# A change to a kernel

A Trainium2 kernel in raw Bass. Each change is traced through the code before it is run; then its result is given, and at the end why.

## The inputs

From the reference program:

~~~python
D_MODEL = 1024
BATCH = 1
SEQ = 256
DEPTH = 2
PLE_DIM = 256
N_EVEN = (DEPTH + 1) // 2
N_ODD = DEPTH // 2
DA_HEADS = 4
DA_HEAD_DIM = 64
DA_V_DIM = 2 * DA_HEAD_DIM
DA_QK_WIDTH = DA_HEADS * 2 * DA_HEAD_DIM
DA_WIDTH = DA_HEADS * DA_V_DIM
ROPE_THETA = 500000.0
ROT_DIM = DA_HEAD_DIM // 4
Q_BLOCK = 128
SC_WIDTH = 512
SC_WIDTH_CONV = 3
EVEN_IN_WIDTH = 3 * DA_QK_WIDTH // 2 * 2 // 2 * 0 + DA_QK_WIDTH * 2 + DA_WIDTH + 3 * SC_WIDTH
GM_WIDTH = D_MODEL
GM_GROUPS = 8
GM_GROUP_CH = GM_WIDTH // GM_GROUPS
GM_CHUNK = 128
D_FF = 2816
N_EXPERTS = 8
TOP_K = 2
MOE_BLOCK = 256
RMS_EPS = 1e-6
LN_EPS = 1e-5
HEAD_DIM = 64
D_MIX = D_MODEL
N_MIXERS = 4
N_GROUP_HEADS = D_MIX // (N_MIXERS * HEAD_DIM)
QB = 128
NEG = -1e30
TINY = 1e-30
BIG = 1e9
SWA_HEADS = N_GROUP_HEADS
SWA_KV_HEADS = 2
SWA_WINDOW = 128
MLA_HEADS = N_GROUP_HEADS
MLA_Q_RANK = 3 * D_MODEL // 16
MLA_KV_RANK = D_MODEL // 8
MLA_NOPE = 64
MLA_ROPE = 32
MLA_V = 64
ROPE_THETA_2 = 10000.0
NSA_CMP_LEN = 32
def setup_inputs(seed=0):
    out = dict(first_inputs(seed))
    for name, value in second_inputs(seed + 1).items():
        if name != "x":
            out[name + "_2"] = value
    return out
def setup_inputs(seed=0):
    import zlib
    import numpy as np
    out = dict(_drawn_inputs(seed))
    spreads = {}
    factors = {'ln_ple': 3.44,
     'c_ln_b': 4.944,
     'norm_mix_g_2': 8.0,
     'norm_mlp_g_2': 4.542,
     'b_ada_2': 2.674,
     'swa_sinks_2': 28.112,
     'mla_q_norm_g_2': 8.0,
     'mla_kv_norm_g_2': 8.0,
     'nsa_cmp_pos_k_2': 8.0,
     'nsa_cmp_pos_v_2': 31.15,
     'nsa_cmp_k_w1_2': 4.334,
     'nsa_cmp_k_w2_2': 4.198,
     'final_norm_g_2': 8.293}
    for name, (base, spread) in spreads.items():
        noise = np.random.default_rng([zlib.crc32(name.encode()), seed]).standard_normal(out[name].shape)
        drawn = base * np.exp(spread * noise) if base else spread * noise
        out[name] = jnp.asarray(drawn.astype(out[name].dtype))
    for name, factor in factors.items():
        out[name] = (out[name] * factor).astype(out[name].dtype)
    return out
~~~

## The kernel

This version passes the check below. Parts that the changes do not touch are left out, as marked.

~~~python
import math
from contextlib import ExitStack
import numpy as np
import concourse.bass as bass
from concourse import mybir
F32 = mybir.dt.float32
F32R = mybir.dt.float32r
I32 = mybir.dt.int32
U32 = mybir.dt.uint32
ALU = mybir.AluOpType
ACT = mybir.ActivationFunctionType
AX = mybir.AxisListType
P = 128
D = 1024
S = 256
KT = D // P
QB = S // P
BANK = 512
SLOT = 2048
HALF = SLOT // 2
RING = 6
# ... lines 22 to 24 left out
NE = 8
# ... lines 26 to 28 left out
NCMP = S // 16 - 1
# ... lines 30 to 42 left out
IN_BANK = (0, 1, 2, 3, 2, 3, 2)
TAIL = 8
# ... lines 45 to 57 left out
B_IN, B_V, B_SMALL, B_CMP, B_OUT, B_MLP = 0, 3, 9, 10, 12, 16
# ... lines 59 to 62 left out
def stream_order():
# ... lines 64 to 66 left out
    for n in range(SLOTS):
        if n in hosts:
            host, first, put = hosts[n], n, 0
        if host is not None:
            l, count = host
# ... lines 72 to 88 left out
def buffers_of_halves():
    moe = range(2 * W_MOE, 2 * W_PLE1)
    buffer = [(m - moe.start) % MOE_PAIRS if m in moe else m % PAIRS for m in range(2 * SLOTS)]
    held, before = {}, []
# ... lines 93 to 97 left out
def reach(done):
    m = done
    while m < 2 * SLOTS and BEFORE[m] < done:
        m += 1
    return m
# ... lines 103 to 132 left out
NORMS = ["mix0", "ffn0", "ple0", "mix1", "ffn1", "ple1", "b0mix", "b0mlp", "b1mix", "b1mlp"]
def attention_groups(block_layer):
# ... lines 135 to 142 stand in the diff
    return 2 * (u % 2) + u // 2 if kind in ("moba", "nsac", "nsas", "nsaw") else u
GROUP_BASE = [0, 4, 16]
# ... lines 145 to 148 left out
def build(nc, a, out):
    stream, consts, pos, c_in_row, lam_in, ln_rows, w_s, sinks, bada_rows, fin_row, x_in = (
        a[n] for n in ("stream", "consts", "pos", "c", "lam", "ln_rows", "w_s", "sinks", "bada_rows", "fin_row", "x"))
    with ExitStack() as ctx:
        def sb(name, shape, dt=F32):
            return ctx.enter_context(nc.sbuf_tensor(name, shape, dt))
        def sem(name):
            return ctx.enter_context(nc.semaphore(name))
        ps = ctx.enter_context(nc.psum_tensor("ps", [P, 8, BANK], F32))
# ... lines 158 to 160 left out
        x_hi = sb("x_hi", [P, KT, S], F32R)
        x_lo = sb("x_lo", [P, KT, S], F32R)
# ... lines 163 to 166 left out
        rows = sb("rows", [P, QB, D])
        ff = sb("ff", [P, 3, BANK])
        arena = sb("arena", [P, 8192])
        grow = sb("grow", [P, 2, D])
# ... lines 171 to 194 left out
        gate = sb("gate", [P, QB, NE + 1])
        most = sb("most", [P, 8])
        most_i = sb("most_i", [P, 1], I32)
        hidc = sb("hidc", [P, 2, 16])
        kcmp = sb("kcmp", [P, 16])
        vcmp = sb("vcmp", [P, 64])
        def col(name, a=0, n=None):
            lo, hi = COLS[name]
            return con[:, lo + a:(lo + a + n if n is not None else hi)]
        ident = col("ident")
        zqk = arena[:, 0:2048].rearrange("p (t s) -> p t s", s=S)
# ... lines 206 to 238 left out
        score = nc.alloc_sbuf_tensor_at("score", [P, 2, 4, S + 1], F32, offset=score_at)
# ... lines 240 to 250 left out
        def bank(b, n=1):
            return ps[:, b:b + n, :].rearrange("p b n -> p (b n)")
# ... lines 253 to 255 left out
        half_done = sem("half_done")
# ... lines 257 to 272 left out
        first_rows = sem("first_rows")
# ... lines 274 to 288 left out
        scores_ready = sem("scores_ready")
        max_ready = sem("max_ready")
# ... lines 291 to 294 left out
        mixed_kept = sem("mixed_kept")
        heads_ready = sem("heads_ready")
        catT_ready = sem("catT_ready")
        catT_hi = sem("catT_hi")
        catT_kept = sem("catT_kept")
# ... lines 300 to 386 left out
        def _(sp):
# ... lines 388 to 404 left out
            for t in range(QB):
                sp.wait_ge(out_ready, t + 1)
                sp.dma_start(out[t * P:(t + 1) * P, :], rows[:, t, :]).then_inc(out_done, 16)
            sp.wait_ge(out_done, 16 * QB)
        @block.tensor
        def _(pe):
            def half_slot(m, shape):
                pe.wait_ge(lo_ready, m + 1)
                return [w.rearrange("p (k n) -> p k n", k=shape) for w in half_buffer(m)]
# ... lines 414 to 418 left out
            def keep_warm(n, b):
                for _ in range(n):
                    pe.matmul(ps[:, b, :], x_hi[:, 6, 0:P], x_lo[:, 4:6, :].rearrange("p a s -> p (a s)"),
                              start=True, stop=True)
            def rowsT(k):
                def turn(t, f):
                    at = ps[:, 4 + f // 2, (f % 2) * S + t * P:(f % 2) * S + (t + 1) * P]
                    c = slice(f * P, (f + 1) * P)
                    return pe.transpose(at, (resid if k == 6 or k in RAW else rows)[:, t, c], ident)
                def scaled(n):
                    if k in RAW:
                        pe.wait_ge(resid_ready, 4 * (k - 1) + 1 + n)
# ... lines 431 to 437 stand in the diff
                scaled(2)
                for f in range(KT):
# ... lines 440 to 456 left out
            def feature_tile(m, b, i):
# ... lines 458 to 462 left out
                last.then_inc(half_done, 1)
# ... lines 464 to 469 left out
            row_end = [None]
            def row_tile(m, lhs, b0, start, stop):
                w = half_slot(m, 1)
                for t in range(QB):
                    row_part(w, t, lhs, b0, start, stop)
                    if t == 1:
                        row_end[0].then_inc(half_done, 1)
            def row_part(w, t, lhs, b0, start, stop):
                for h in range(2):
                    row_end[0] = product(ps[:, b0 + 2 * t + h, :], [v[:, t * P:(t + 1) * P] for v in lhs],
                                            [v[:, 0, h * BANK:(h + 1) * BANK] for v in w], start, stop)
            def last_rows(m, lhs, b0, start):
                w = []
                for t in range(QB):
                    for n in range(len(lhs)):
# ... lines 485 to 487 left out
                        if t == 1:
                            row_end[0].then_inc(half_done, 1)
                    if t == 0:
                        row_end[0].then_inc(first_rows, 1)
            def cat_of_heads(v, k):
                return v[:, k // 2, k % 2 * S:(k % 2 + 1) * S]
            def row_product(n0, b0, branch=False, at_four=None):
                whole = KT - 3 if branch else KT
                for k in range(whole):
                    if k == 4 and at_four is not None:
                        at_four()
                    x_tile(k)
                    lhs = (x_hi[:, k, :], x_lo[:, k, :])
                    if at_four is not None and k < 4:
                        lhs = (cat_of_heads(h_hi, k), cat_of_heads(h_lo, k))
                    row_tile(2 * n0 + k, lhs, b0, k == 0, k == KT - 1)
                if branch:
                    last_rows(2 * n0 + whole, [(x_hi[:, k, :], x_lo[:, k, :]) for k in range(whole, KT)], b0, False)
            def value_rows(n0, b0=4, between=None):
                for k in range(KT):
# ... lines 508 to 514 left out
                    if k % 2:
                        last.then_inc(half_done, 1)
            def cat_transpose(tiles_):
                for t in range(QB):
                    for half in range(tiles_ // 4):
                        for i in range(4):
                            f = 4 * half + i
                            last = pe.transpose(ps[:, 4 + 2 * t + half, i * P:(i + 1) * P],
                                                rows[:, t, f * P:(f + 1) * P], ident)
                        last.then_inc(catT_ready, 1)
            def attention_parts(layer):
                groups = attention_groups(layer)
                base = GROUP_BASE[0 if layer is None else layer + 1]
# ... lines 528 to 538 stand in the diff
                        if kind == "diff":
                            r, h = 64 * (u // 2), 2 * hg + u % 2
                            q, k = zqk[r:r + 64, h, qs], zqk[r:r + 64, 4 + h, 0:kw]
                        elif kind == "swa":
                            r = 64 * (u // 2)
                            q, k = zT[r:r + 64, T_SWAQ + u % 2, qs], zT[r:r + 64, T_SWAK, 0:kw]
                        elif kind == "moba":
                            r = 64 * (u // 2)
                            q, k = zT[r:r + 64, T_MOBQ + u % 2, qs], zT[r:r + 64, T_MOBK + u % 2, 0:kw]
                        elif kind == "mla":
                            q, k = qm[:, u, qs], km[:, u, 0:kw]
                        else:
                            r = 64 * (u // 2)
# ... lines 552 to 559 stand in the diff
                    g = base + i
                    pe.wait_ge(exp_ready, g + 1)
                    pe.wait_ge(probT_kept, g)
                    nkb = 1 if kind == "nsac" else qb + 1
                    kp = NCMP if kind == "nsac" else P
                    for u in range(4):
                        for kb in range(nkb):
                            n = u * nkb + kb
                            last = pe.transpose(ps[0:kp, 4 + n // 4, (n % 4) * P:(n % 4 + 1) * P],
                                                score[:, g % 2, u, kb * P:kb * P + kp], ident)
                    last.then_inc(probT_ready, 1)
                def mix(i):
                    kind, qb, hg = groups[i]
                    g = base + i
                    pe.wait_ge(probT_kept, g + 1)
                    if layer is not None:
                        if i >= 1:
                            pe.wait_ge(mixed_kept, g)
                    elif i >= 2:
                        pe.wait_ge(mixed_kept, g - 1)
                    nkb = 1 if kind == "nsac" else qb + 1
                    kp = NCMP if kind == "nsac" else P
                    vw = P if kind == "diff" else 64
                    for u in range(4):
                        o = head_of(kind, u)
                        for kb in range(nkb):
# ... lines 586 to 596 left out
                            elif kind == "mla":
                                v = vm[:, kb, o * 64:o * 64 + 64]
                            else:
                                v = vcmp[0:kp, :]
                            last = pe.matmul(ps[:, mix_bank(layer, g), o * vw:(o + 1) * vw],
                                             probT[0:kp, g % 2, u * nkb + kb, :], v,
# ... lines 603 to 619 stand in the diff
                for s, b in enumerate(banks):
                    for i in range(2):
                        feature_tile(2 * (n + s) + i, b, i)
            def down(n, j, ready, first, final):
# ... lines 624 to 662 left out
            scores, transposes, mix = attention_parts(None)
# ... lines 664 to 681 left out
            pe.wait_ge(catT_kept, 2)
            row_product(W_OUT0, 4, branch=True, at_four=lambda: pe.wait_ge(conv_ready, 1))
            rowsT(1)
            swiglu(W_FFN0)
            def ple(layer, n0):
                row_product(n0, 0)
                pe.wait_ge(ple_split, layer + 1)
# ... lines 689 to 911 left out
            for l in range(2):
# ... lines 913 to 944 left out
                def mla_queries():
# ... lines 946 to 953 left out
                    last.then_inc(half_done, 1)
# ... lines 955 to 962 left out
                def mla_values():
# ... lines 964 to 969 left out
                    last.then_inc(half_done, 1)
# ... lines 971 to 979 left out
                def compress(which, h):
# ... lines 981 to 988 left out
                    last.then_inc(half_done, 1)
# ... lines 990 to 1001 left out
                dense = [(lambda: in_tile(4, (0,)), lambda: in_tile(4, (1,))),
# ... lines 1003 to 1005 left out
                         (mla_values, lambda: compress(0, 0)),
# ... lines 1007 to 1013 stand in the diff
                for i, (first, second) in enumerate(dense):
                    first()
                    if i == 1:
                        pe.wait_ge(projT_kept, job0 + 5)
# ... lines 1018 to 1034 stand in the diff
                    return step0 + j + 1
                n = n0 + B_MLP
# ... lines 1037 to 1044 left out
        def _(dve):
# ... lines 1046 to 1051 left out
            def fold(slot):
                l, q = slot // ADA_SLOTS, PLACE["ada", slot]
                dve.wait_ge(landed[q % RING], 16 * (q // RING + 1))
                for h in range(2):
                    i = 2 * (slot % ADA_SLOTS) + h
                    src = ring[:, q % RING, h * HALF:(h + 1) * HALF]
# ... lines 1058 to 1073 left out
            def split_to(m_end):
                for m in range(split_at[0], min(m_end, split_end[0])):
                    if m % 2 == 0:
                        for slot in ada_before(m // 2):
                            fold(slot)
                    dve.wait_ge(hi_ready, m + 1)
                    a = m % 2 * HALF
                    hi, lo = half_buffer(m)
                    q = PLACE["work", m // 2]
                    dve.tensor_tensor(lo, ring[:, q % RING, a:a + HALF], hi.bitcast(F32), ALU.subtract)\
                        .then_inc(lo_ready, 1)
                    split_at[0] = m + 1
            def slots_done(n):
                split_to(reach(2 * n))
                dve.wait_ge(half_done, 2 * n)
# ... lines 1089 to 1092 left out
            def root(src, n, scale, eps):
                dve.tensor_scalar(stat[:, 0:n], src, scale, eps, ALU.mult, ALU.add).then_inc(root_asked, 1)
# ... lines 1095 to 1124 left out
            def scale(k, t):
# ... lines 1126 to 1129 left out
                else:
                    r = stat[:, 2 * t + 1:2 * t + 2] if k == 6 else stat[:, t:t + 1]
                    src, dst = (rows, resid) if k == 6 else (resid, rows)
# ... lines 1133 to 1140 left out
                    for c in [slice(0, D)] if t == 0 else [slice(0, BANK), slice(BANK, D)]:
                        dve.tensor_scalar(dst[:, t, c], src[:, t, c], r, None, ALU.mult).then_inc(rows_scaled, 1)
            def norm(k, gain, shift=None, next_half=None, before=None, between=None, early=False):
# ... lines 1144 to 1166 left out
                for f in range(KT):
                    for ahead_ in turns.get(f, ()):
                        modulate(ahead_)
                    dve.wait_ge(normed_hi, KT * NORM_AT[k] + (f + 1 if shift is not None else f // 2 * 2 + 2))
                    hi = x_hi[:, f, :].bitcast(F32)
                    if shift is not None:
# ... lines 1173 to 1176 left out
                        ins = dve.tensor_tensor(x_lo[:, f, :], xT[:, f, :], hi, ALU.subtract)
                    else:
                        ins = dve.scalar_tensor_tensor(out=x_lo[:, f, :], in0=ps[:, 4 + f // 2, (f % 2) * S:(f % 2 + 1) * S],
                                                       scalar=gain[:, f:f + 1], in1=hi, op0=ALU.mult, op1=ALU.subtract)
                    ins.then_inc(normed, 1)
# ... lines 1182 to 1188 stand in the diff
                    if t == 0:
# ... lines 1190 to 1196 stand in the diff
                    soon = gate is None or first_half
                    if t == 0:
                        dve.tensor_tensor(resid[:, t, :], resid[:, t, :], src, ALU.add).then_inc(resid_ready, 2)
                        if first_half:
                            split_to(2 * end + first_half)
                    if t == (0 if soon else 1) and k not in RAW:
                        ask_root(k, 0)
                    if t == 1:
                        for h in range(2):
                            c = slice(h * BANK, (h + 1) * BANK)
                            dve.tensor_tensor(resid[:, t, c], resid[:, t, c], src[:, c], ALU.add)\
                                .then_inc(resid_ready, 1)
                if k not in RAW:
                    scale(k, 0)
# ... lines 1211 to 1213 left out
            def attention_parts(layer):
                groups = attention_groups(layer)
                base = GROUP_BASE[0 if layer is None else layer + 1]
                def soften(i):
# ... lines 1218 to 1224 stand in the diff
                        dve.wait_ge(probT_ready, g - 1)
                    if kind == "swa":
                        dve.tensor_copy(score[:, g % 2, :, kw:kw + 1].rearrange("p u o -> p (u o)"),
                                        nsink[:, layer, :])
                    if kind in ("diff", "mla"):
                        table = col("causal", qb * S, kw)
                    else:
                        table = {"swa": col("window", qb * S, kw), "nsac": col("nsac", qb * NCMP, NCMP)}\
                            .get(kind, col("alibi", qb * S, kw))
                    for u in range(4):
                        o = head_of(kind, u)
                        slope = SLOPES[{"swa": 0, "moba": 2}.get(kind, 1) + 3 * o]
                        scale = {"mla": 96.0 ** -0.5, "diff": 0.125}.get(kind, slope)
                        start = -GUARD
                        if kind == "swa":
                            start = nsink[:, layer, o:o + 1]
                        dve.tensor_tensor_reduce(out=sc[:, u, :], in0=src[:, u, :], in1=table, scale=-scale,
                                                 scalar=start, op0=ALU.add, op1=ALU.min,
                                                 accum_out=soft[:, g % 4, 0, u:u + 1]).then_inc(max_ready, 1)
                def finish(i):
                    kind, qb, hg = groups[i]
                    g = base + i
# ... lines 1247 to 1251 left out
                    src = ps[:, mix_bank(layer, g), 0:4 * w].rearrange("p (u n) -> p u n", u=4)
# ... lines 1253 to 1261 left out
                    if kind.startswith("nsa"):
                        b = "csw".index(kind[3])
                        if (kind, qb) == ("nsas", 0):
                            dve.wait_ge(gates_ready, layer + 1)
# ... lines 1266 to 1276 left out
                                link(ins)
                    else:
# ... lines 1279 to 1292 stand in the diff
            hids = [0]
            def hidden(j, ready, done, paired):
# ... lines 1295 to 1306 left out
            def keep_heads(gain):
                for t in range(QB):
                    dve.wait_ge(catT_hi, t + 1)
                    hi, lo = (v[:, :, :].rearrange("p a (b s) -> p (a b) s", b=2)[:, :, t * P:(t + 1) * P]
                              for v in (h_hi, h_lo))
                    dve.scalar_tensor_tensor(out=lo, in0=ps[:, 4 + 2 * t, :].rearrange("p (f s) -> p f s", f=4),
                                             scalar=gain, in1=hi.bitcast(F32), op0=ALU.mult, op1=ALU.subtract)\
                        .then_inc(catT_kept, 1)
            def keep_gated(t):
                for half in range(2):
                    dve.wait_ge(catT_hi, 2 + 2 * t + half + 1)
                    at = slice(None), slice(4 * half, 4 * half + 4), slice(t * P, (t + 1) * P)
                    dve.tensor_tensor(x_lo[at], ps[:, 2 * t + half, :].rearrange("p (f s) -> p f s", f=4),
                                      x_hi[at].bitcast(F32), ALU.subtract).then_inc(catT_kept, 1)
            def keep_cat(count, before, gain=None):
                for n in range(count):
                    dve.wait_ge(catT_hi, before + n + 1)
                    t, h = (n, 0) if count == 2 else (n // 2, n % 2)
                    at = slice(None), slice(4 * h, 4 * h + 4), slice(t * P, (t + 1) * P)
                    src = ps[:, 4 + 2 * t + h, :].rearrange("p (f s) -> p f s", f=4)
                    hi = x_hi[at].bitcast(F32)
                    if gain is None:
                        ins = dve.tensor_tensor(x_lo[at], src, hi, ALU.subtract)
                    else:
# ... lines 1331 to 1336 stand in the diff
                dve.tensor_tensor(ada[:, c], ada_sums[:, c], col("bada", 32 * l + 16 * i, 16), ALU.add)\
                    .then_inc(ada_taken, 1)
# ... lines 1339 to 1389 left out
            def table(v):
# ... lines 1391 to 1711 left out
            for l in range(2):
# ... lines 1713 to 1773 left out
                def rope_queries():
                    dve.wait_ge(mlarot_ready, 2 * l + 2)
                    tmp = scratch[:, 0:4 * S].rearrange("p (h s) -> p h s", h=4)
                    link(dve.tensor_tensor(tmp, bank(2, 2).rearrange("p (h s) -> p h s", h=4), rep(sm, 4), ALU.mult))
# ... lines 1778 to 1784 stand in the diff
                    split_to(reach(h0 + STEP_HALVES[i][0]))
                    if i >= 1:
                        finish(i - 1)
                    soften(i + 1)
# ... lines 1789 to 1800 stand in the diff
                    hidden(j, lambda j: base + j + 1, n0 + B_MLP + mlp_up(j) + 1, False)
                if l == 1:
                    dve.wait_ge(fin_in, 32)
                add_branch(8 + 2 * l, n0 + B_ALL, grow[:, 1, :])
# ... lines 1805 to 1807 left out
        def _(act):
# ... lines 1809 to 1814 left out
            def split_to(m_end):
                for m in range(split_at[0], min(m_end, split_end[0])):
                    q, a = PLACE["work", m // 2], m % 2 * HALF
                    act.wait_ge(landed[q % RING], 16 * (q // RING + 1))
                    if BEFORE[m] >= 0:
                        act.wait_ge(half_done, BEFORE[m] + 1)
                    act.activation(half_buffer(m)[0], ring[:, q % RING, a:a + HALF], ACT.Copy).then_inc(hi_ready, 1)
                    split_at[0] = m + 1
            def slots_done(n):
                split_to(reach(2 * n))
                act.wait_ge(half_done, 2 * n)
            def square(src, junk, n):
                act.activation(junk, src, ACT.Square, accum_out=stat[:, n:n + 1]).then_inc(squared, 1)
# ... lines 1828 to 1890 left out
            def keep_tiles(dst, count, n0, first=0):
                for s in range(first, count):
                    slots_done(n0 + s + 1)
                    act.activation(dst[:, 2 * s:2 * s + 2, :].rearrange("p a s -> p (a s)"),
                                   ps[:, s % 4, :], ACT.Copy).then_inc(projT_kept, 1)
            def keep_input(n0, s):
                slots_done(n0 + IN_AT[s] + 1)
                src = ps[:, IN_BANK[s], :].rearrange("p (a s) -> p a s", a=2)
# ... lines 1899 to 1911 left out
            def attention_parts(layer):
                groups = attention_groups(layer)
                base = GROUP_BASE[0 if layer is None else layer + 1]
                def exps(i):
                    kind, qb, hg = groups[i]
                    g = base + i
                    kw = NCMP if kind == "nsac" else P * (qb + 1) + (kind == "swa")
                    for u in range(4):
                        o = head_of(kind, u)
                        sc = score[:, g % 2, u, 0:kw]
                        act.wait_ge(max_ready, 4 * g + u + 1)
                        ins = act.activation(sc, sc, ACT.Exp, bias=soft[:, g % 4, 0, u:u + 1], scale=-1.0,
                                             accum_out=soft[:, g % 4, 1, o:o + 1])
                    ins.then_inc(exp_ready, 1)
                def keep(i):
                    kind, qb, hg = groups[i]
                    g = base + i
                    nkb = 1 if kind == "nsac" else qb + 1
                    kp = NCMP if kind == "nsac" else P
                    act.wait_ge(probT_ready, g + 1)
                    if i >= 2:
                        act.wait_ge(mixed_ready, g - 1)
# ... lines 1934 to 1945 stand in the diff
                    act.activation(h_hi[:, :, :].rearrange("p a (b s) -> p (a b) s", b=2)[:, :, t * P:(t + 1) * P],
                                   ps[:, 4 + 2 * t, :].rearrange("p (f s) -> p f s", f=4),
                                   ACT.Copy, scale=gain).then_inc(catT_hi, 1)
            def keep_cat(count, before, gain=None):
                for n in range(count):
                    act.wait_ge(catT_ready, before + n + 1)
                    t, half = (n, 0) if count == 2 else (n // 2, n % 2)
# ... lines 1953 to 1958 stand in the diff
                    .then_inc(act_ready, 1)
# ... lines 1960 to 1968 left out
            act.activation(v1.rearrange("p b n -> p (b n)"), bank(0, 2), ACT.Copy).then_inc(vrows_kept, 1)
# ... lines 1970 to 1974 left out
            exps, keep = attention_parts(None)
# ... lines 1976 to 2001 left out
            def ple(layer):
                slots_done((W_PLE0, W_PLE1)[layer] + 4)
                roots_of((2, 5)[layer])
                for b in range(4):
                    act.activation(rows[:, b // 2, (b % 2) * BANK:(b % 2 + 1) * BANK], ps[:, b, :], ACT.Sigmoid,
                                   scale=stat[:, b // 2:b // 2 + 1]).then_inc(ple_gated, 1)
# ... lines 2008 to 2020 left out
            def gelu(dst, b0, t):
                for half in range(2):
                    act.activation(dst[:, t, half * BANK:(half + 1) * BANK], ps[:, b0 + 2 * t + half, :], ACT.Gelu,
                                   scale=stat[:, t:t + 1]).then_inc(gelu_done, 1)
# ... lines 2025 to 2150 left out
            for l in range(2):
# ... lines 2152 to 2161 left out
                act.activation(v2.rearrange("p b n -> p (b n)"), bank(4, 2), ACT.Copy).then_inc(vrows_kept, 1)
# ... lines 2163 to 2169 left out
                def keep_queries():
                    act.wait_ge(half_done, h0 + 2 * B_SMALL + 1)
                    act.activation(qm.rearrange("p h s -> p (h s)"), bank(2, 2), ACT.Copy).then_inc(mlaheads_kept, 1)
# ... lines 2173 to 2176 left out
                def keep_values():
                    act.wait_ge(half_done, h0 + 2 * B_SMALL + 2)
                    act.activation(vm.rearrange("p b n -> p (b n)"), bank(2), ACT.Copy).then_inc(mlaheads_kept, 1)
                def activate_blocks():
                    act.wait_ge(half_done, h0 + 2 * B_OUT)
                    act.activation(hidr[0:NCMP].rearrange("p v n -> p (v n)"), ps[0:NCMP, 7, 0:2 * P],
                                   ACT.Gelu_apprx_tanh).then_inc(cmpact_ready, 1)
                def keep_columns():
                    act.wait_ge(cmpT_ready, l + 1)
                    act.activation(hidc[:, :, 0:NCMP], ps[:, 7, 0:32].rearrange("p (v n) -> p v n", v=2)[:, :, 0:NCMP],
                                   ACT.Copy).then_inc(cmpact_ready, 1)
                def keep_blocks():
                    act.wait_ge(cmp_ready, l + 1)
                    link(act.activation(kcmp[:, 0:NCMP], ps[:, 7, 32:32 + NCMP], ACT.Copy))
                    act.activation(vcmp[0:NCMP, :], ps[0:NCMP, 7, 64:128], ACT.Copy).then_inc(cmp_kept, 1)
# ... lines 2192 to 2198 stand in the diff
                    if i in after_first:
                        after_first[i]()
                    keep(i)
                    split_to(reach(h0 + STEP_HALVES[i][1]))
                    if i < 2:
                        exps(i + 1)
                    if i in after_second:
# ... lines 2206 to 2214 stand in the diff
                    act.dma_start(ln_g, fin_row[1].partition_broadcast(P)).then_inc(fin_in, 16)
                if l == 0:
# ... lines 2217 to 2226 left out
        def _(pool):
# ... lines 2228 to 2245 left out
            pool.affine_select(out=ws, in_=ws, pattern=[[0, 8], [1, P]], compare_op=ALU.is_ge, fill=0.0,
                               base=0, channel_multiplier=-1).then_inc(ws_masked, 1)
# ... lines 2248 to 2251 left out
            pool.wait_ge(mixed_kept, GROUP_BASE[1] + 12)
# ... lines 2253 to 2261 left out
def row_slots(w):
    return [row_tiles(w[j:j + 256], 2) for j in range(0, w.shape[0], 256)]
# ... lines 2264 to 2275 left out
        both = np.concatenate([w[:, 256 * j:256 * (j + 1)] for w in (w1, w3)], 1)
        out.append([row_tiles(both[0:512], 4), row_tiles(both[512:1024], 4)])
    return out
def lay_out(i):
    f = np.float32
    slots = []
# ... lines 2282 to 2304 left out
    for l in range(2):
# ... lines 2306 to 2311 left out
        at = 0
# ... lines 2313 to 2323 left out
        tiles = tile_slots(np.concatenate(cols, 1))
# ... lines 2325 to 2333 left out
            small[:, 1024 + 128 * h:1024 + 128 * h + 64] = ukv[:, h, 0:64]
        small[:, 1536:1792] = ukv[:, :, 64:128].reshape(128, 256)
# ... lines 2336 to 2342 stand in the diff
                slots.append(a[j])
            if j >= 1:
                slots.append(b[j - 1])
    assert len(slots) == SLOTS, (len(slots), SLOTS)
# ... lines 2347 to 2367 left out
    for n, (kind, first) in enumerate((("swa", 0), ("nsas", 1), ("moba", 2))):
# ... lines 2369 to 2442 left out
~~~

## The check

Each version is built for the chip and then run in the instruction-level simulator with its race detector on. The run must end, and the outputs must be finite and agree with the reference within bounds. A version can fail by a data race, a semaphore race, a deadlock, NaN or inf, wrong values, a read of memory that it has not written, or a refusal by the build. The simulator fills memory that was never written with NaN and refuses most reads of bytes that still belong to an earlier tile.

## Change 1, to the kernel above

~~~diff
--- before.py
+++ after.py
@@ -135,8 +135,9 @@
     if block_layer is None:
         return [("diff", qb, hg) for hg in range(2) for qb in range(QB)]
     return [(kind, qb, 0) for kind in ("swa", "moba", "nsas", "nsaw", "mla", "nsac") for qb in range(QB)]
-def score_bank(block_layer, g, i):
-    return 0 if block_layer is None or i <= TAIL else 2 * (g % 2)
+def score_bank(block_layer, i):
+    return 0 if block_layer is None or i < TAIL else 2
+OUT_TILES = (0, 1, 6, 7, 2, 3, 4, 5)
 def mix_bank(block_layer, g):
     return 6 + g % 2 if block_layer is None else 6
 def head_of(kind, u):
@@ -431,7 +432,7 @@
                     else:
                         pe.wait_ge(rows_scaled, SCALED_AT[k] + n)
                 if k in (1, 4, 6, 7, 9):
-                    keep_warm(18, 2)
+                    keep_warm(18, 6 if k in (7, 9) else 2)
                 scaled(1)
                 for f in range(4):
                     turn(0, f)
@@ -528,11 +529,9 @@
                 def scores(i):
                     kind, qb, hg = groups[i]
                     g = base + i
-                    b = score_bank(layer, g, i)
-                    if i >= 1 and (layer is None or i <= TAIL):
+                    b = score_bank(layer, i)
+                    if i >= 1 and (layer is None or i not in (TAIL, TAIL + 2, TAIL + 3)):
                         pe.wait_ge(max_ready, 4 * g)
-                    elif i >= 2:
-                        pe.wait_ge(max_ready, 4 * (g - 1))
                     kw = NCMP if kind == "nsac" else P * (qb + 1)
                     qs = slice(qb * P, (qb + 1) * P)
                     for u in range(4):
@@ -552,8 +551,11 @@
                             q = zT[r:r + 64, T_NSAQ + u % 2, qs]
                             k = {"nsac": kcmp[r:r + 64, 0:NCMP], "nsas": zT[r:r + 64, T_KS, 0:kw],
                                  "nsaw": zT[r:r + 64, T_KW, 0:kw]}[kind]
-                        last = pe.matmul(ps[:, b + u // 2, (u % 2) * S:(u % 2) * S + kw], q, k,
-                                         start=True, stop=True)
+                        at = ps[:, b + u // 2, (u % 2) * S:(u % 2) * S + kw]
+                        if kind == "nsac":
+                            c = S * qb + 64 * u
+                            at = ps[:, 7, c:c + kw]
+                        last = pe.matmul(at, q, k, start=True, stop=True)
                     last.then_inc(scores_ready, 1)
                 def transposes(i):
                     kind, qb, hg = groups[i]
@@ -603,17 +605,6 @@
                                              start=kb == 0, stop=kb == nkb - 1)
                     last.then_inc(mixed_ready, 1)
                 return scores, transposes, mix
-            def attention_rest(parts, first, count, warm=0):
-                scores, transposes, mix = parts
-                for i in range(first, count):
-                    if i + 2 < count:
-                        scores(i + 2)
-                    keep_warm(warm, 7)
-                    transposes(i)
-                    if i > first:
-                        mix(i - 1)
-                    keep_warm(warm, 7)
-                mix(count - 1)
             def up(n, banks, j, ready):
                 if j >= 2:
                     pe.wait_ge(hid_ready, ready(j - 2))
@@ -1007,7 +998,24 @@
                          (mla_rotations, lambda: compress(0, 1)),
                          (lambda: compress(1, 0), lambda: compress(1, 1)),
                          (compressed_columns, compressed_heads)]
-                parts = scores, transposes, mix = attention_parts(l)
+                o0 = 2 * (n0 + B_OUT)
+                def out_lhs(n):
+                    return x_hi[:, OUT_TILES[n], :], x_lo[:, OUT_TILES[n], :]
+                def first_heads():
+                    pe.wait_ge(max_ready, 4 * (GROUP_BASE[1 + l] + TAIL))
+                    for t in range(QB):
+                        for i in range(4):
+                            f = OUT_TILES[i]
+                            last = pe.transpose(ps[:, t, i * P:(i + 1) * P], rows[:, t, f * P:(f + 1) * P], ident)
+                        last.then_inc(catT_ready, 1)
+                def two_heads(f0, b):
+                    for t in range(QB):
+                        for i in range(2):
+                            f = f0 + i
+                            last = pe.transpose(ps[:, b, (2 * t + i) * P:(2 * t + i + 1) * P],
+                                                rows[:, t, f * P:(f + 1) * P], ident)
+                    last.then_inc(catT_ready, 1)
+                scores, transposes, mix = attention_parts(l)
                 pe.wait_ge(projT_kept, job0 + 3)
                 scores(0)
                 pe.wait_ge(vrows_kept, 2 + l)
@@ -1018,17 +1026,50 @@
                     if i + 1 == TAIL:
                         pe.wait_ge(mla_ready, l + 1)
                     scores(i + 1)
+                    if i + 1 == TAIL:
+                        first_heads()
                     transposes(i)
                     second()
                     mix(i)
                 scores(TAIL + 1)
+                transposes(TAIL)
+                pe.wait_ge(catT_kept, 6 + 4 * l + 2)
+                w = [half_slot(o0 + n, 1) for n in range(3)]
+                for n in range(3):
+                    row_part(w[n], 0, out_lhs(n), 0, n == 0, False)
+                mix(TAIL)
                 pe.wait_ge(cmp_kept, l + 1)
-                attention_rest(parts, TAIL, 12, 5)
-                pe.wait_ge(mixed_kept, GROUP_BASE[1 + l] + 12)
+                scores(TAIL + 2)
+                transposes(TAIL + 1)
+                pe.wait_ge(max_ready, 4 * (GROUP_BASE[1 + l] + TAIL + 2))
+                for n in range(3):
+                    row_part(w[n], 1, out_lhs(n), 0, n == 0, False)
+                    row_end[0].then_inc(half_done, 1)
+                scores(TAIL + 3)
+                mix(TAIL + 1)
+                transposes(TAIL + 2)
+                row_tile(o0 + 3, out_lhs(3), 0, False, False)
+                pe.wait_ge(mixed_kept, GROUP_BASE[1 + l] + TAIL + 2)
+                two_heads(2, 5)
+                mix(TAIL + 2)
+                transposes(TAIL + 3)
+                pe.wait_ge(catT_kept, 6 + 4 * l + 3)
+                row_tile(o0 + 4, out_lhs(4), 0, False, False)
+                mix(TAIL + 3)
                 pe.wait_ge(heads_ready, 2 + l)
-                cat_transpose(8)
-                pe.wait_ge(catT_kept, 10 + 4 * l)
-                row_product(n0 + B_OUT, 4, branch=True)
+                two_heads(4, 4)
+                w = []
+                for t in range(QB):
+                    for n in range(5, KT):
+                        if t == 0:
+                            w.append(half_slot(o0 + n, 1))
+                        if (t, n) == (0, 6):
+                            pe.wait_ge(catT_kept, 6 + 4 * l + 4)
+                        row_part(w[n - 5], t, out_lhs(n), 0, False, n == KT - 1)
+                        if t == 1:
+                            row_end[0].then_inc(half_done, 1)
+                    if t == 0:
+                        row_end[0].then_inc(first_rows, 1)
                 rowsT(7 + 2 * l)
                 step0 = J1 + l * J2
                 def ready(j):
@@ -1182,7 +1223,7 @@
             def gain(k):
                 return col("gain", 8 * k, 8)
             branches = [0]
-            def add_branch(k, end, gate=None, first_half=0):
+            def add_branch(k, end, gate=None, first_half=0, b0=4):
                 split_to(2 * end)
                 branches[0] += 1
                 for t in range(QB):
@@ -1190,7 +1231,7 @@
                         dve.wait_ge(first_rows, branches[0])
                     else:
                         dve.wait_ge(half_done, 2 * end)
-                    src = bank(4 + 2 * t, 2)
+                    src = bank(b0 + 2 * t, 2)
                     if gate is not None:
                         link(dve.tensor_tensor(rows[:, t, :], src, gate, ALU.mult))
                         src = rows[:, t, :]
@@ -1218,7 +1259,9 @@
                     kind, qb, hg = groups[i]
                     g = base + i
                     kw = NCMP if kind == "nsac" else P * (qb + 1)
-                    src = bank(score_bank(layer, g, i), 2).rearrange("p (u k) -> p u k", u=4)[:, :, 0:kw]
+                    src = bank(score_bank(layer, i), 2).rearrange("p (u k) -> p u k", u=4)[:, :, 0:kw]
+                    if kind == "nsac":
+                        src = ps[:, 7, S * qb:S * (qb + 1)].rearrange("p (u k) -> p u k", u=4)[:, :, 0:kw]
                     sc = score[:, g % 2, :, 0:kw]
                     dve.wait_ge(scores_ready, g + 1)
                     if i >= 2:
@@ -1279,14 +1322,6 @@
                         dve.wait_ge(mixed_ready, g + 1)
                         link_kept(dve.tensor_tensor(dst, src, bc(rden, 64), ALU.mult), g)
                 return soften, finish
-            def attention_rest(parts, first, count):
-                soften, finish = parts
-                for i in range(first, count):
-                    if i + 2 < count:
-                        soften(i + 2)
-                    if i > first:
-                        finish(i - 1)
-                finish(count - 1)
             def link_kept(ins, g):
                 ins.then_inc(mixed_kept, 1)
                 dve.wait_ge(mixed_kept, g + 1)
@@ -1331,6 +1366,18 @@
                         ins = dve.scalar_tensor_tensor(out=x_lo[at], in0=src, scalar=gain, in1=hi,
                                                        op0=ALU.mult, op1=ALU.subtract)
                     ins.then_inc(catT_kept, 1)
+            def first_heads(before):
+                for t in range(QB):
+                    dve.wait_ge(catT_hi, before + t + 1)
+                    hi, lo = (v.rearrange("p (a b) s -> p a b s", b=2)[:, 0:4:3, :, t * P:(t + 1) * P]
+                              for v in (x_hi, x_lo))
+                    dve.tensor_tensor(lo, ps[:, t, :].rearrange("p (a b s) -> p a b s", a=2, b=2), hi.bitcast(F32),
+                                      ALU.subtract).then_inc(catT_kept, 1)
+            def two_heads(f0, b, before):
+                dve.wait_ge(catT_hi, before + 1)
+                hi, lo = (v[:, f0:f0 + 2, :].rearrange("p f (t s) -> p t f s", t=2) for v in (x_hi, x_lo))
+                dve.tensor_tensor(lo, ps[:, b, :].rearrange("p (t f s) -> p t f s", t=2, f=2), hi.bitcast(F32),
+                                  ALU.subtract).then_inc(catT_kept, 1)
             def take_columns(l, i):
                 dve.wait_ge(folded, 2 * ADA_SLOTS * l + COLUMNS)
                 c = slice(16 * i, 16 * i + 16)
@@ -1778,7 +1825,7 @@
                     link(dve.tensor_tensor(qm, qm, rep(cm, 4), ALU.mult))
                     dve.tensor_tensor(qm, qm, tmp, ALU.add).then_inc(mla_ready, 1)
                 extra = {0: scale_latents, 1: split_latents, 3: blocks_of_keys, 4: rope_key, 5: rope_queries}
-                parts = soften, finish = attention_parts(l)
+                soften, finish = attention_parts(l)
                 split_to(reach(h0 + 12))
                 soften(0)
                 for i in range(TAIL):
@@ -1789,12 +1836,24 @@
                     if i in extra:
                         extra[i]()
                     split_to(reach(h0 + STEP_HALVES[i][1]))
+                o0, cat0 = 2 * (n0 + B_OUT), 6 + 4 * l
+                first_heads(cat0)
                 finish(TAIL - 1)
                 soften(TAIL + 1)
-                attention_rest(parts, TAIL, 12)
-                keep_cat(4, 6 + 4 * l)
+                finish(TAIL)
+                soften(TAIL + 2)
+                split_to(reach(o0 + 1))
+                soften(TAIL + 3)
+                finish(TAIL + 1)
+                split_to(reach(o0 + 3))
+                two_heads(2, 5, cat0 + 2)
+                finish(TAIL + 2)
+                split_to(reach(o0 + 4))
+                finish(TAIL + 3)
+                split_to(reach(o0 + 5))
+                two_heads(4, 4, cat0 + 3)
                 dve.wait_ge(gates_kept, 4 * (l + 1))
-                add_branch(7 + 2 * l, n0 + B_OUT + 4, grow[:, 0, :], first_half=1)
+                add_branch(7 + 2 * l, n0 + B_OUT + 4, grow[:, 0, :], first_half=1, b0=0)
                 norm(7 + 2 * l, modg[:, 1, :], ada[:, 16:24], next_half=2 * (n0 + B_MLP) + 2)
                 base = J1 + l * J2
                 for j in range(J2):
@@ -1934,12 +1993,6 @@
                     act.activation(probT[0:kp, g % 2, 0:4 * nkb, :].rearrange("p a b -> p (a b)"),
                                    bank(4, 2)[0:kp, 0:4 * nkb * P], ACT.Copy).then_inc(probT_kept, 1)
                 return exps, keep
-            def attention_rest(parts, first, count):
-                exps, keep = parts
-                for i in range(first, count):
-                    keep(i)
-                    if i + 2 < count:
-                        exps(i + 2)
             def keep_heads(gain):
                 for t in range(QB):
                     act.wait_ge(catT_ready, t + 1)
@@ -1953,6 +2006,16 @@
                     act.activation(x_hi[:, 4 * half:4 * half + 4, t * P:(t + 1) * P],
                                    ps[:, 4 + 2 * t + half, :].rearrange("p (f s) -> p f s", f=4),
                                    ACT.Copy, scale=1.0 if gain is None else gain).then_inc(catT_hi, 1)
+            def first_heads(before):
+                for t in range(QB):
+                    act.wait_ge(catT_ready, before + t + 1)
+                    act.activation(x_hi.rearrange("p (a b) s -> p a b s", b=2)[:, 0:4:3, :, t * P:(t + 1) * P],
+                                   ps[:, t, :].rearrange("p (a b s) -> p a b s", a=2, b=2), ACT.Copy)\
+                        .then_inc(catT_hi, 1)
+            def two_heads(f0, b, before):
+                act.wait_ge(catT_ready, before + 1)
+                act.activation(x_hi[:, f0:f0 + 2, :].rearrange("p f (t s) -> p t f s", t=2),
+                               ps[:, b, :].rearrange("p (t f s) -> p t f s", t=2, f=2), ACT.Copy).then_inc(catT_hi, 1)
             def activations(j, done, func, paired):
                 slots_done(done)
                 act.activation(acth[:, j % 2, :], ps[:, (2 if paired else 1) * (j % 2), :], func)\
@@ -2192,7 +2255,7 @@
                 after_first = {3: keep_queries, 4: keep_values, 7: keep_columns}
                 after_second = {0: lambda: keep_input(n0, 4), 1: lambda: keep_input(n0, 5),
                                 2: lambda: keep_input(n0, 6), 3: keep_keys, 6: activate_blocks, 7: keep_blocks}
-                parts = exps, keep = attention_parts(l)
+                exps, keep = attention_parts(l)
                 exps(0)
                 for i in range(TAIL):
                     split_to(reach(h0 + STEP_HALVES[i][0]))
@@ -2206,9 +2269,20 @@
                         after_second[i]()
                     if i >= 2:
                         exps(i + 1)
+                o0, cat0 = 2 * (n0 + B_OUT), 6 + 4 * l
+                first_heads(cat0)
                 exps(TAIL + 1)
-                attention_rest(parts, TAIL, 12)
-                keep_cat(4, 6 + 4 * l)
+                keep(TAIL)
+                exps(TAIL + 2)
+                keep(TAIL + 1)
+                split_to(reach(o0 + 1))
+                exps(TAIL + 3)
+                keep(TAIL + 2)
+                split_to(reach(o0 + 3))
+                two_heads(2, 5, cat0 + 2)
+                keep(TAIL + 3)
+                split_to(reach(o0 + 5))
+                two_heads(4, 4, cat0 + 3)
                 split_to(2 * (n0 + B_MLP) + 1)
                 norm_hi(7 + 2 * l, 2 * (n0 + B_MLP) + PAIRS)
                 if l == 1:
@@ -2336,7 +2410,8 @@
         slots.append(small)
         for n in ("nsa_cmp_k_w1_2", "nsa_cmp_v_w1_2"):
             slots.append(row_tiles(np.asarray(i[n])[l], 16))
-        slots += row_slots(np.asarray(i["w_out_2"])[l])
+        by_heads = row_slots(np.asarray(i["w_out_2"])[l])
+        slots += [by_heads[n // 2] for n in OUT_TILES[::2]]
         a, b = tile_slots(np.asarray(i["w_up_2"])[l]), row_slots(np.asarray(i["w_down_2"])[l])
         for j in range(J2 + 1):
             if j < J2:
~~~

### Trace

1. Hunks in order.
- `score_bank`: block layers use bank 0 for i<8, bank 2 for i≥8; `OUT_TILES` added.
- `keep_warm(18, 6)` for k=7, 9.
- PE `scores`: `max_ready` wait 4g, skipped at i=8, 10, 11.
- nsac scores move to bank 7, column `S*qb+64*u`.
- `attention_rest` removed on PE, DVE, ACT.
- PE `first_heads` writes banks 0, 1; `two_heads` writes bank 5 or 4; w_out accumulates in banks 0–3, interleaved with groups 8–11.
- `add_branch` gains `b0`; `soften` reads nsac from bank 7.
- DVE and ACT `first_heads`/`two_heads` write `x_lo`/`x_hi`, counting `catT_hi`, `catT_kept`.
- Host reorders the w_out slots.

2. Groups and counts. With base B: 0,1 swa; 2,3 moba; 4,5 nsas; 6,7 nsaw; 8,9 mla; 10,11 nsac. `catT_ready`, `catT_hi` and `catT_kept` each gain 2+1+1=4 per layer, as `cat_transpose(8)` gave. With cat0=6 for l=0, the PE waits 8, 9, 10 match, and the old constant `10 + 4 * l` is the total. `half_done`: 3 (n=0..2) +1 +1 +3 = 8 increments, in order o0..o0+7. `first_rows`: one. The counts agree.

3. Banks 0–3.
- `first_heads` waits `max_ready ≥ 4(B+8)`, so `soften(7)` has read banks 0–1.
- `scores(8)` writes banks 2–3 with no wait, as its skipped wait guarded banks 0–1. The last printed readers are `keep_values` (bank 2) and `rope_queries`, which increments `mla_ready`; PE waits on that just before. Waits inside the dense steps are left out.
- `scores(9)` waits 4(B+9), after `soften(8)`.
- Row part t=0 (banks 0, 1) follows `catT_kept ≥ cat0+2`.
- Row part t=1 (banks 2, 3) follows `max_ready ≥ 4(B+10)`, after `soften(9)`.
- Later matmuls with start (scores 10/11, mix, transposes) hit banks 4–7 only, so the open groups keep their bits. `keep_warm(18, 6)` avoids bank 2, which `add_branch(b0=0)` reads.
These bank reuses close.

4. Does `first_heads` read `rows` tiles 0, 1, 6, 7 after they are final? Four mixers of 256 columns: host tile pairs are `by_heads[0], [3], [1], [2]`, matching lhs order 0,1,6,7,2,3,4,5. `two_heads(2)` waits for finish(9) (mla), and `two_heads(4)` for `heads_ready` (nsa). That leaves swa (groups 0, 1) and moba (2, 3). DVE runs `finish(3)` at i=4, whose `link_kept` waits for completion before `soften(5)`; `max_ready ≥ 4(B+8)` comes later. The destination lines of `finish` are left out. Ordered.

5. Overwriting `x_hi`/`x_lo` tiles 0, 1, 6, 7: PE readers precede the transposes that increment `catT_ready`. PE reads them after `catT_kept`. Tiles 4, 5 are read at n=6 after `catT_kept ≥ cat0+4`; n=5 uses tile 3, covered by cat0+3. Fine.

6. Bank 7, first nsac group. `scores(10)` follows `cmp_kept ≥ l+1`, which ends ACT's `keep_blocks` reads (the `kcmp` copy is linked). It writes columns 0–14, 64–78, 128–142, 192–206. DVE `soften(10)` waits `scores_ready ≥ B+11` and reads `ps[:, 7, 0:256]` four times, incrementing `max_ready` to 4(B+10)+1 … 4(B+11).

7. Bank 7, second nsac group. `scores(11)` writes `ps[:, 7, 256+64u : +15]` with `start=True`. Its own wait is skipped (`TAIL + 3`). Does anything else put it after `soften(10)`? PE waits between `scores(10)` and `scores(11)`:
- `transposes(9)`: `exp_ready ≥ B+10`, `probT_kept ≥ B+9`. These come from `exps(9)` and `keep(8)`, whose latest wait on DVE is `max_ready ≥ 4(B+10)`, from `soften(9)`.
- `max_ready ≥ 4(B+10)`: again `soften(9)`.
- `row_part` with `w` already held: no wait printed; `product` is left out.
None reaches `soften(10)`. PE may write bank 7 columns 256+ while DVE reads columns 0–206 of bank 7, all 128 partitions. The Trainium skill, page "PSUM — Partial Sum Buffer", states that a PE write and a DVE read in one bank × quadrant collide even on disjoint columns, and that guarding goes by bank. On the DVE side, `soften(10)` waits `scores_ready ≥ B+11` and `probT_ready ≥ B+9` only, both earlier on PE than `scores(11)`. No edge exists in either direction in the printed lines. The old `elif i >= 2` branch used alternating bank pairs, which kept these two apart.

8. An indirect edge through `half_slot`? The three `half_slot` waits (`lo_ready ≥ o0+3`) stand before `mix(8)`, and so before `scores(10)`; they cannot depend on `soften(10)`. The next is in `row_tile(o0+3)`, after `scores(11)`. The gap of step 7 remains open.

9. Banks 4–5 in the tail.
- `two_heads(2, 5)` follows `transposes(10)`. For nsac nkb=1, n=0..3, so transposes use bank 4 only, and `keep(10)` reads `bank(4, 2)[0:15, 0:512]`, bank 4 only. The last bank-5 reader is `keep(9)`, covered by `probT_kept ≥ B+10` in `mix(9)`.
- `transposes(11)` waits `probT_kept ≥ B+11`, after `keep(10)`.
- `two_heads(4, 4)` follows `mix(11)`, which waits `probT_kept ≥ B+12`.
- DVE reads follow ACT via `catT_hi`. Bank 5 reads end before `catT_kept ≥ cat0+3`.
No conflict there.

10. Deadlock test. PE waits `catT_kept ≥ cat0+2` after `transposes(8)`. DVE `first_heads` precedes `finish(7)` and needs ACT `first_heads`, which follows `exps(8)` and needs the PE transposes issued before `transposes(7)`. `transposes(8)` needs `exps(8)` and `keep(7)`, both earlier on ACT. DVE `split_to(reach(o0+1))` needs `hi_ready` from ACT after `keep(9)`, which needs `transposes(9)`, and `half_done ≥ o0+1`, given before `scores(11)`. `reach(o0+3)` needs three increments, also given there. `reach(o0+5)` on ACT follows `keep(11)`; PE gives o0+4 right after `transposes(11)` once DVE `two_heads(2,5)` is done, which precedes it on DVE. DVE `split_to(reach(o0+4))` needs ACT's split to `reach(o0+5)`, after `keep(11)`; PE `row_tile(o0+4)` needs `lo_ready ≥ o0+5`, covered if `reach(o0+3)` ≥ o0+5; `PAIRS` is left out. `mix(11)` needs finish(10), which comes before that split. No cycle appears.

11. Operands. The new copies have three free dims after the partition (a, b, s and t, f, s), one PSUM input each, fp32/f32r as in `keep_cat`. The step `0:4:3` picks a=0, 3, tiles 0, 1, 6, 7, matching PSUM order (a b) = i. No space is added.

12. Weighing. Counts, values and the other bank reuses close. The one open place is bank 7: `scores(11)` writes it with no order against the reads of `soften(10)`. The twelve or more matmuls of the t=1 row parts delay it in time but order nothing. The bytes are disjoint, so the fault is a bank conflict; the first-mm clear touches bits, not data, so values would stay right if the conflict went unflagged. The forecast is a data race of the PSUM bank kind.

Verdict before the run: it fails with a data race (chance of passing: 36 in 100).

### Result

The version failed with a data race.

~~~text
PsumBankConflict: PSUM bank conflict (core 0): PE WRITE(ps) and the earlier PE WRITE(ps) both use PSUM bank 7, partitions 0-31, and nothing orders them: the earlier instruction is PE instruction #7057 and engine PE is only synchronized with PE instructions through #7033. PSUM collision: two Tensor Engine matmuls from different row tiles (stationary operands at SBUF partitions 0 and 64, tiling mode 64x128) write the same PSUM bank quadrant (partitions 0-127 and 0-127) without ordering. The PE array runs different row tiles of one tiling mode concurrently; on trn2 this is NRT error 1004 (PSUM_COLLISION) at 4 or more fp32 columns per matmul and silently wrong sums at 1-2 columns.
Prior Instruction I-11432 :  PE Matmult out=[dt.float32@ps_set+3648:[[4096, 128], [1, 15]]] in=[dt.float32@kcmp_set:[[16, 64], [1, 15]], dt.float32@arena_set+1792:[[8192, 64], [1, 128]]] start_tensor_calc=True stop_tensor_calc=True tile_size=(64, 128) tile_position=(0, 0) 
Current Instruction I-11433 :  PE Matmult out=[dt.float32@ps_set+3712:[[4096, 128], [1, 15]]] in=[dt.float32@kcmp_set+1024:[[16, 64], [1, 15]], dt.float32@arena_set+525824:[[8192, 64], [1, 128]]] start_tensor_calc=True stop_tensor_calc=True tile_size=(64, 128) tile_position=(64, 0) 
~~~

## Trying a fix

Both writers in the message are PE matmuls of `scores(10)`, `qb=0`. Bank 7 starts at 7*512=3584, so prior `ps_set+3648` is column 64 (`u=1`, `r=0`) and current `ps_set+3712` is column 128 (`u=2`, `r=64`). The old `b + u // 2` separated these row tiles by bank; `at = ps[:, 7, c:c + kw]` joins them, and queue order does not order row tiles. The same slip joins `u=3` of `scores(10)` to `u=0` of `scores(11)`, where step 7 also found the DVE reads unordered. A repair can order completion of `u=1` before `u=2`, and `soften(10)` before `scores(11)`. A semaphore on `u=1` and the restored `max_ready` wait supply both; a second bank would need further waits, as banks 0 to 6 have other uses.

~~~diff
--- before.py
+++ after.py
@@ -289,4 +289,5 @@
         lam_exp = sem("lam_exp")
         scores_ready = sem("scores_ready")
+        nsac_rows = sem("nsac_rows")
         max_ready = sem("max_ready")
         exp_ready = sem("exp_ready")
@@ -531,5 +532,5 @@
                     g = base + i
                     b = score_bank(layer, i)
-                    if i >= 1 and (layer is None or i not in (TAIL, TAIL + 2, TAIL + 3)):
+                    if i >= 1 and (layer is None or i not in (TAIL, TAIL + 2)):
                         pe.wait_ge(max_ready, 4 * g)
                     kw = NCMP if kind == "nsac" else P * (qb + 1)
@@ -557,4 +558,7 @@
                             at = ps[:, 7, c:c + kw]
                         last = pe.matmul(at, q, k, start=True, stop=True)
+                        if kind == "nsac" and u == 1:
+                            last.then_inc(nsac_rows, 1)
+                            pe.wait_ge(nsac_rows, 2 * layer + qb + 1)
                     last.then_inc(scores_ready, 1)
                 def transposes(i):
~~~

The new semaphore counts 1, 2 in layer 0 and 3, 4 in layer 1, so each `u=2` follows completion of its `u=1`. `scores(11)` now waits for `4 * g`, the last `soften(10)` read, which itself follows `scores(10)`. DVE reaches `soften(10)` from `mix(8)` and `scores(10)`, both earlier on PE, so no cycle arises. Remaining risks are the semaphore total and a fault in the left-out lines that the first one hid. Chance of passing: 82 in 100.

The patched version passed the check.

The run confirms that the patched version passes; it was not run on a chip. The patch cures the fault: `u=2` now waits for `u=1`, and `scores(11)` waits for `soften(10)`. Neither part was tested alone. The restored wait leaves the matmuls of `scores(10)` as they were, so the reported pair needs the semaphore; the need for the restored wait rests on the printed lines alone. No message reports the pair of `u=3` of `scores(10)` and `u=0` of `scores(11)`: full-height products stand between the two, so that the slip joins them too is not shown. The restored wait orders them in any case. It gives up the overlap of the two row tiles, and of `scores(11)` with `soften(10)`. Another place to mend is a second bank for `u=2, 3`, with waits for its other users.

## Why change 1 failed

Matmuls from different row tiles of one tiling mode run concurrently, so two of them must not write one bank quadrant unordered, even on disjoint columns. The message states the rule, and the Trainium skill, page "PSUM — Partial Sum Buffer", agrees. In the passing kernel `ps[:, b + u // 2, ...]` gave each row tile its own bank. A chip would be harmed: 15 columns exceed the 4 from which that page reports the error.

The trace in hindsight. Right outcome, wrong cause: the trace blamed `scores(11)` writing bank 7 against `soften(10)` reading it (step 7 decided), while the reported pair is PE against PE within `scores(10)`. Step 6 listed the four column ranges correctly and never checked `r = 64 * (u // 2)`. Step 12 is false: "The one open place is bank 7: `scores(11)`"; the row-tile pairs inside each nsac `scores` call were open too. Its clause "values would stay right if the conflict went unflagged" is false for a chip as well: by the same page, a colliding PSUM read can return wrong data even where no error is raised. Step 7's gap holds in the printed lines, but no run tested it alone; the patched version closes it with the restored `max_ready` wait. Steps 3, 4, 7 and 10 rested on left-out lines (dense waits, `finish` destinations, `product`, `PAIRS`); the patched version's pass shows no fault there for steps 3, 4 and 10, and does not test step 7, whose wait it restores.

To carry over. When a change packs several matmul outputs into one PSUM bank, compare the start partitions of their operands: matmuls from different row tiles of one tiling mode (here 0 and 64) that write the same partition quadrants need separate banks or an ordering between them, even on disjoint columns.
